# A change to a kernel

A Trainium2 kernel in raw Bass. Each change is traced through the code before it is run; then its result is given, and at the end why.

## The inputs

From the reference program:

~~~python
D_MODEL = 2048
BATCH = 1
SEQ = 256
DEPTH = 1
DEC_BATCH = 8
DEC_SEQ = 4
PAST_LEN = 2048
PAGE_SIZE = 128
MIX_A = D_MODEL // 2
MIX_B = D_MODEL - MIX_A
A_HEAD = 64
A_HEADS = MIX_A // A_HEAD
A_DECAY_RANK = 64
A_ICL_RANK = 64
A_GATE_RANK = 128
A_GN_EPS = A_HEAD * 1e-5
B_HEADS = 4
B_DV = MIX_B // B_HEADS
B_DQK = B_DV // 2
B_CONV = 4
B_CHUNK = 64
PEER_HEADS = 8
PEER_NKEYS = 128
PEER_NEXP = PEER_NKEYS * PEER_NKEYS
PEER_DKEY = 256
PEER_TOPK = 16
PEER_BLOCK = 128
NORM_EPS = 1e-6
A_SHIFT_COLS = 3 * MIX_A + A_DECAY_RANK + A_ICL_RANK + A_GATE_RANK
B_QK_COLS = 2 * B_HEADS * B_DQK
B_REST_COLS = 2 * MIX_B + 2 * B_HEADS
N_IN = A_SHIFT_COLS + B_QK_COLS + B_REST_COLS
A_SPLITS = (MIX_A, 2 * MIX_A, 3 * MIX_A, 3 * MIX_A + A_DECAY_RANK, 3 * MIX_A + A_DECAY_RANK + A_ICL_RANK)
B_SPLITS = (MIX_B, 2 * MIX_B, 2 * MIX_B + B_HEADS)
kernel_name = 'hybrid_rwkv7_mlstm_peer_step'
~~~

The reference program's inputs, by name, type and shape:

~~~text
x_prompt: float32 [1, 256, 2048]
x_sample: float32 [8, 4, 2048]
c_prompt: float32 [1, 2048]
c_sample: float32 [8, 2048]
state_rwkv_shift: float32 [1, 8, 3328]
state_rwkv_wkv: float32 [1, 8, 16, 64, 64]
state_mlstm_conv: float32 [1, 8, 3, 1024]
state_mlstm_C: float32 [1, 8, 4, 128, 256]
state_mlstm_n: float32 [1, 8, 4, 128]
state_mlstm_m: float32 [1, 8, 4]
w_ada: float32 [1, 2048, 12288]
b_ada: float32 [1, 12288]
norm_mix_g: float32 [1, 2048]
w_in: float32 [1, 2048, 6408]
a_mu: float32 [1, 3328]
a_w0: float32 [1, 1024]
a_w2: float32 [1, 64, 1024]
a_a0: float32 [1, 1024]
a_a2: float32 [1, 64, 1024]
a_g2: float32 [1, 128, 1024]
a_kk: float32 [1, 1024]
a_ka: float32 [1, 1024]
a_rk: float32 [1, 16, 64]
a_lnw: float32 [1, 1024]
a_lnb: float32 [1, 1024]
b_conv_w: float32 [1, 4, 1024]
b_conv_b: float32 [1, 1024]
b_ig_bias: float32 [1, 4]
b_fg_bias: float32 [1, 4]
b_norm_g: float32 [1, 1024]
w_out: float32 [1, 2048, 2048]
norm_ffn_g: float32 [1, 2048]
peer_wq: float32 [1, 2048, 2048]
peer_keys: float32 [1, 2, 8, 128, 128]
peer_u: float32 [1, 16384, 2048]
peer_v: float32 [1, 16384, 2048]
w_ada_final: float32 [2048, 4096]
b_ada_final: float32 [4096]
norm_final_g: float32 [2048]
~~~

## The kernel

This version passes the check below. Parts that the changes do not touch are left out, as marked.

~~~python
import math
from contextlib import ExitStack
import numpy as np
import concourse.bass as bass
from concourse import mybir
F32 = mybir.dt.float32
F32R = mybir.dt.float32r
U32 = mybir.dt.uint32
ALU = mybir.AluOpType
ACT = mybir.ActivationFunctionType
AX = mybir.AxisListType
P = 128
D = 2048
KT = D // P
TP, NB, TS = 256, 8, 4
SM = NB * TS
N = TP + SM
NS = NB + 1
MIX = D // 2
MT = MIX // P
AH, AHD = 16, 64
SHIFT = 3 * MIX + 256
AT = SHIFT // P
BH, DQK, DV = 4, 128, 256
# ... lines 25 to 30 left out
def columns(sizes):
    at, out = 0, {}
    for name, n in sizes:
        out[name] = (at, n)
        at += n
    return out, at
CST0, CST0_N = columns([("ident", P), ("ones", P), ("iota", P)])
LEVELS = 7
CST1, CST1_N = columns([
    ("blk", P), ("level", LEVELS * P), ("strict", P), ("incl", P), ("slevel", 2 * SM), ("sstrict", SM), ("sincl", SM),
    ("seq", NB), ("wreset", N), ("breset", N), ("mreset", N), ("sel", BH * P), ("fold", 16), ("seqcol", NB * SM)])
PRM, PRM_N = columns([
    ("mu", AT), ("w0", MT), ("a0", MT), ("kk", MT), ("ka", MT), ("rk", MT), ("lnw", MT), ("lnb", MT),
    ("convw", CONV * MT), ("convb", MT), ("bnorm", MT), ("gmix", KT), ("gffn", KT), ("gfin", KT),
    ("bada", 8 * KT), ("gatebias", 1), ("eps", 1), ("gneps", 1), ("zero", 1)])
ARENA = 53208
RING_SLOTS = 4
M_CST0 = 0
M_MODS = M_CST0 + CST0_N
M_PRM = M_MODS + 8 * KT * NS
M_RING = (M_PRM + PRM_N + 7) // 8 * 8
# ... lines 52 to 58 stand in the diff
M_YMIX = M_ADAS + D
M_H = M_YMIX + KT * N
M_Q = M_H + KT * N
QUARTER = NK // 4
M_HI2 = M_BASE
M_H2 = M_HI2 + 2 * D
# ... lines 65 to 113 left out
    def link(self, ins):
        self.n = self.n + 1
        ins.then_inc(self.sem, 1)
        self.eng.wait_ge(self.sem, self.n)
def build(nc, T):
    ctx = ExitStack()
    with ctx:
        kept = ctx.enter_context(nc.sbuf_tensor("kept", [P, M_BASE], F32))
        staged = ctx.enter_context(nc.sbuf_tensor("staged", [P, ARENA - M_BASE], F32))
        ps = [ctx.enter_context(nc.psum_tensor(f"bank{i}", [P, 512], F32)) for i in range(8)]
        sems = {}
        def S(name):
            if name not in sems:
                sems[name] = ctx.enter_context(nc.semaphore(name))
            return sems[name]
        def words(at, *dims, rows=P, first=0):
            mem, at = (kept, at) if at < M_BASE else (staged, at - M_BASE)
            v = mem[first:first + rows, at:at + math.prod(dims)]
            if len(dims) > 1:
                names = "abcd"[:len(dims)]
                v = v.rearrange(f"p ({' '.join(names)}) -> p {' '.join(names)}", **dict(zip(names[1:], dims[1:])))
            return v
        def cst0(name, rows=P):
# ... lines 137 to 139 left out
        def prm(name, i=None, n=1, rows=P, first=0):
            at, size = PRM[name]
            return words(M_PRM + at + (i or 0), n if i is not None else size, rows=rows, first=first)
        def aux(name, *dims, rows=P):
            return words(M_AUX + AUX[name][0], *(dims or (AUX[name][1],)), rows=rows)
        def over(v, axis, n):
            v = v.unsqueeze(axis)
            return v.broadcast_to([n if i == axis else d for i, d in enumerate(v.shape)])
        ident, ones, iota = cst0("ident"), cst0("ones"), cst0("iota")
        blk = cst1("blk")
        mods = words(M_MODS, 8, KT, NS)
        SH_A, SC_A, G_A, SH_C, SC_C, G_C, SH_F, SC_F = range(8)
# ... lines 152 to 155 left out
        hT = words(M_H, KT, N)
        xT = words(M_Q, KT, N)
        xsq = words(M_Q + KT * N, KT, N)
        rms = words(M_Q + 2 * KT * N, 2, N)
        gain = words(M_Q + 2 * KT * N + 2 * N, KT, NS)
# ... lines 161 to 164 left out
        ZQS = ZQW + 5
        zq = words(q0, 2, ZQS)
        conv = words(q0 + 2 * ZQS, 2, ZQS)
# ... lines 168 to 177 left out
        q4 = q3 + MT * NS * 3 + AT * NS + NS
        ZXW = TP + 1 + NB * 5
# ... lines 180 to 192 left out
        DW = TP + P + SM
        dd = words(q0, 2, DW)
        qw = words(q0 + 2 * DW, 2, SM)
        assert 2 * DW + 2 * SM <= 4 * ZQS
# ... lines 197 to 203 stand in the diff
        q10 = q8 + 2 * N + BH * NS
        cring = words(M_H, 2, NB, DV)
        za = ARENA - (2 * MT + 2) * N
        assert q10 <= za, (q10, za)
# ... lines 208 to 224 left out
        cen_s = words(m2 + 3 * MT * CH, MT, NB)
        m3 = m2 + 3 * MT * CH + MT * NB
# ... lines 227 to 232 left out
        gram = words(M_H, HG, 4, L)
        Ti = words(m1 + flat, HG, L)
        Tt = words(m1 + flat + HG * L, HG, L)
        X = words(M_AUX + AUX["w2"][0], HG, L)
# ... lines 237 to 243 stand in the diff
        Ti_s = words(m1 + flat, HG, SM, rows=SM)
        Tt_s = words(m1 + flat + HG * L, HG, SM, rows=SM)
        X_s = words(M_AUX + AUX["w2"][0], HG, SM, rows=SM)
        masked_s = words(M_AUX + AUX["a2"][0], HG, SM, rows=SM)
        W_s = words(M_AUX + AUX["a2"][0], HW, rows=SM)
        SA_s = words(M_AUX + AUX["a2"][0] + HW, HW, rows=SM)
        wkv_s = words(M_Q, MT, NB, AHD)
        bk_s = words(m3 + 2 * MT * AHD, HW, rows=2 * SM)
        bk_rows = [words(m3 + 2 * MT * AHD, HW, rows=SM, first=SM * q) for q in range(2)]
        sam = words(M_Q + MT * NB * AHD, 4, NB, AHD, rows=2 * SM)
        sam_rows = [words(M_Q + MT * NB * AHD, 4, NB, AHD, rows=SM, first=SM * q) for q in range(2)]
# ... lines 255 to 291 left out
        gain3 = words(M_ACTS + 2 * KT * N + 2 * N, KT, NS)
# ... lines 293 to 301 left out
        ring_lo = parts("ring_lo", M_RING, RING_SLOTS, D)
        hi_front = [parts("hi_front0", M_ADAS, D), parts("hi_front1", q5, D)]
        hi_peer = parts("hi_peer", M_HI2, 2, D)
        h_hi, h_lo = parts("h_hi", q5 + D, KT, N), parts("h_lo", M_H, KT, N)
        assert q5 + D + KT * N <= za
        y_hi, y_lo = parts("y_hi", m_yhi, KT, N), parts("y_lo", M_YMIX, KT, N)
        h2_hi, h2_lo = parts("h2_hi", M_H2HI, KT, N), parts("h2_lo", M_H2, KT, N)
        act_hi, act_lo = parts("act_hi", M_VACT, 2, 2, N), parts("act_lo", M_VACT + 4 * N, 2, 2, N)
# ... lines 310 to 319 stand in the diff
        SEG = QUARTER
        segments = [("u", 0), ("u", 1), ("v", 0), ("u", 2), ("v", 1), ("u", 3), ("v", 2), ("v", 3)]
        n_end = n_p + len(segments) * SEG
        landed = [S(f"slot{i}_landed") for i in range(RING_SLOTS)]
        used = S("weights_used")
# ... lines 325 to 331 stand in the diff
        def hi_slot(n):
            return hi_front[n % 2] if n < n_ada1 else hi_peer[:, n % 2]
        class Inverse:
            def __init__(self, it):
# ... lines 336 to 341 left out
                self.t_sum = (4 * (LEVELS - 2) + 2) * prompt + sample
                self.t_added = (4 * (LEVELS - 1) + 2) * prompt + 3 * sample
            def each(self, eng, middle, last):
                if self.levels > 2:
# ... lines 346 to 352 stand in the diff
            def load(n, src, i=0, wait=True):
                if wait:
                    sp.wait_ge(used, i * RING_SLOTS + (n - RING_SLOTS + 1))
                sp.dma_start(ring[n % RING_SLOTS], src).then_inc(landed[n % RING_SLOTS], 16)
            def ada(j):
                part = ada_order[j]
                w, at = (T["w_ada"], part * D) if part < 6 else (T["w_adaf"], (part - 6) * D)
                for kt in range(KT):
                    n = (n_ada0 + j * KT if j < 2 else n_ada1 + (j - 2) * KT) + kt
                    load(n, w[kt * P:(kt + 1) * P, at:at + D], wait=n >= RING_SLOTS)
            def tiles(n, src, count, at=0):
                with sp.Fori(0, count // RING_SLOTS) as i:
                    for j in range(RING_SLOTS):
                        load(n + j, src[bass.ds(i * RING_SLOTS + (at + j), 1)].rearrange("o p c -> (o p) c"), i)
            def load_gates(q, i, slot):
                sp.wait_ge(S("gates_applied"), i * 2 + (8 * (q - 1) + slot + 1))
                at = bass.ds(i * (2 * CHUNK * QUARTER) + slot * CHUNK * QUARTER, CHUNK * QUARTER)
# ... lines 370 to 379 stand in the diff
            tiles(n_q, T["w_q"], KT)
            v_dram = T["peer_v"].rearrange("(a b) d -> b a d", b=NK)
            for s, (what, q) in enumerate(segments):
                n0 = n_p + s * SEG
# ... lines 384 to 386 left out
                if what == "u" and q < 2:
                    tiles(n0, T["peer_u"], SEG, q * QUARTER)
                elif what == "u":
                    with sp.Fori(0, SEG // 8) as i:
                        for j in range(8):
                            load(n0 + j, T["peer_u"][bass.ds(i * 8 + (q * QUARTER + j), 1)].rearrange("o p c -> (o p) c"),
# ... lines 393 to 395 left out
                else:
                    for half in range(2):
                        with sp.Fori(0, SEG // 16) as i:
                            for j in range(8):
                                n = n0 + half * SEG // 2 + j
                                src = v_dram[bass.ds(i * 16 + (q * QUARTER + 2 * j), 2), :,
                                             half * D // 2:(half + 1) * D // 2]
                                sp.wait_ge(used, i * 8 + (n - RING_SLOTS + 1))
# ... lines 404 to 407 left out
            for half in range(2):
                sp.wait_ge(S("y_done"), half + 1)
                sp.wait_ge(S("y_done_act"), half + 1)
                sp.dma_start(T["y"][:, half * 8:(half + 1) * 8], yn[:, half * 8:(half + 1) * 8]).then_inc(S("y_stored"), 16)
            sp.wait_ge(S("y_stored"), 32)
        @block.gpsimd
        def _(pool):
            for name, count in (("z_free", 2), ("zq_free", 2), ("zx_free", 2), ("out_free", 2), ("q_free", 2),
# ... lines 416 to 421 stand in the diff
                pool.dma_start(T["c_p"][h], c_out[:, h % 2]).then_inc(S(f"cp_stored{h % 2}"), 16)
            def lo(n, i=0):
                for c in range(2):
                    cols = slice(c * D // 2, (c + 1) * D // 2)
                    pool.wait_ge(S("hi_ready"), i * 8 + (2 * dense_index(n) + c + 1))
                    pool.tensor_tensor(ring_lo[:, n % RING_SLOTS, cols], ring[n % RING_SLOTS][:, cols],
                                       hi_slot(n)[:, cols].bitcast(F32), ALU.subtract).then_inc(S("lo_ready"), 1)
            def lo_tiles(n, count):
                with pool.Fori(0, count // RING_SLOTS) as i:
# ... lines 431 to 439 stand in the diff
                pool.dma_start(cring[:, h % 2], T["c0"][h]).then_inc(S(f"c_landed{h % 2}"), 16)
                if h >= 1:
                    store_c(h - 1)
                if h == 1:
                    pool.dma_start(T["m_all"], mo).then_inc(S("small_stored"), 16)
                    pool.dma_start(T["conv_all"], cvo).then_inc(S("small_stored"), 16)
                    pool.dma_start(T["shift_all"], sho).then_inc(S("small_stored"), 16)
            store_c(BH - 1)
            pool.wait_ge(S("c_new"), BH)
            pool.dma_start(T["n_all"], n_out).then_inc(S("small_stored"), 16)
# ... lines 450 to 454 left out
            pool.dma_start(T["wkv_p"], state).then_inc(S("wkv_stored"), 16)
            pool.dma_start(wkv_s, T["wkv0"]).then_inc(S("wkv_landed"), 16)
            pool.wait_ge(S("wkv_new"), MT)
            pool.dma_start(T["wkv_s"], wkv_s).then_inc(S("wkv_stored"), 16)
            pool.wait_ge(S("wkv_stored"), 32)
            pool.wait_ge(S("gated"), MT)
            pool.dma_start(x1, T["x"]).then_inc(S("x_again"), 16)
            pool.dma_start(keys, T["keys"]).then_inc(S("keys_landed"), 16)
# ... lines 463 to 466 left out
        def _(pe):
            def matmul(out, lhsT, rhs, start=True, stop=True):
                return pe.matmul(out, lhsT, rhs, start=start, stop=stop)
            def turn(out, in_):
                return pe.transpose(out, in_, ident[0:in_.shape[0], 0:in_.shape[0]])
            def norm_sum(sq, first, bank, parts, step=0):
                for kt in range(parts):
                    if kt == 0 or step:
                        pe.wait_ge(S("squares"), first + kt * step)
# ... lines 476 to 482 left out
            def ada_quarter(j, quarter):
                if quarter == 0 and j > 0:
                    if j != 2:
                        ada_turn(j - 1)
                    pe.wait_ge(S("mods_raw"), j)
                for kt in range(4 * quarter, 4 * quarter + 4):
# ... lines 489 to 494 left out
                    mm.then_inc(used, 1)
# ... lines 496 to 499 left out
            def dense(n, hi, lo, i, bank, split=None):
                w_hi, w_lo = hi_slot(n), ring_lo[:, n % RING_SLOTS]
                for kt in range(KT):
                    if kt % 8 == 0:
                        pe.wait_ge(S("lo_ready"), i * 8 + (2 * dense_index(n) + kt // 8 + 1))
                        if split:
                            pe.wait_ge(S("act_split"), 2 * split - 1 + kt // 8)
                    cols = slice(kt * P, (kt + 1) * P)
                    for e, (w, a) in enumerate(((w_hi, hi), (w_hi, lo), (w_lo, hi))):
                        mm = matmul(ps[bank][:, 0:N], w[:, cols], a[:, kt, :], kt == 0 and e == 0,
                                    kt == KT - 1 and e == 2)
                mm.then_inc(used, 1)
# ... lines 512 to 517 left out
            for q in range(4):
                ada_quarter(0, q)
            pe.wait_ge(S("const_in"), 48)
            norm_sum(xsq, 1, 0, KT)
# ... lines 522 to 546 stand in the diff
                if u >= 2:
                    pe.wait_ge(S("bc_done"), u - 1)
                matmul(ps[2 + u % 2][:, 0:N], cst1("sel", BH, P, rows=BH)[:, h, :],
                       row["em" if q else "mx"]).then_inc(S("bc_ready"), 1)
# ... lines 551 to 571 left out
            for h in range(BH):
# ... lines 573 to 605 left out
                for u in range(NS):
                    if u >= 3 or h > 0:
                        pe.wait_ge(S("upd_used"), h * NS + u - 2)
# ... lines 609 to 615 left out
                pe.wait_ge(S("upd_used"), (h + 1) * NS)
# ... lines 617 to 625 left out
            def head_sums(src, ready, made, taken):
                pe.wait_ge(S(ready), 1)
# ... lines 628 to 769 left out
            for f in range(MT):
# ... lines 771 to 774 left out
                matmul(ps[f % 2][:, 0:N], blk, tn[:, f % 2, :]).then_inc(S("var_sum"), 1)
                matmul(ps[2 + f % 2][:, 0:N], aux("g2")[:, f * P:(f + 1) * P], low[:, 1, :]).then_inc(S("gate_sum"), 1)
# ... lines 777 to 809 left out
            def u_segment(s, q):
                n0 = n_p + s * SEG
# ... lines 812 to 817 left out
            def v_tile(n, i, first, last, taken):
# ... lines 819 to 832 left out
                mm.then_inc(used, 1)
            def v_segment(s, q):
                n0 = n_p + s * SEG
# ... lines 836 to 862 left out
        def _(act):
            chain = Chain(act, S("act_step"))
            eps = prm("eps", 0)
            def activate(out, in_, func, **kw):
                return act.activation(out, in_, func, **kw)
            def copy(out, in_):
                return act.activation(out, in_, ACT.Copy)
            def root(out, in_, scale, bias):
                return act.activation(out, in_, ACT.Sqrt, bias=bias, scale=scale)
            def norm_root(roots, c, bank):
# ... lines 873 to 879 stand in the diff
                ins.then_inc(done, 1)
            def affine_split(dst, dst_hi, gains, shift, c):
                for half in range(2):
                    affine(dst, gains, shift, c, half, S("h_ready_act"))
                    for ready in ("h_ready", "h_ready_act"):
                        act.wait_ge(S(ready), 2 * (c - 1) + half + 1)
                    split_hi(dst, dst_hi, half)
            def ada_take(j):
                act.wait_ge(used, (n_ada0 + (j + 1) * KT) if j < 2 else (n_ada1 + (j - 1) * KT))
# ... lines 889 to 891 left out
            def ada_store(j):
                act.wait_ge(S("ada_turned"), j + 1)
                copy(mods[:, ada_order[j]].rearrange("p k s -> p (k s)"), ps[4][:, 0:KT * NS]).then_inc(S("mods_raw"), 1)
# ... lines 895 to 902 left out
            def hi(n, i=0):
                act.wait_ge(landed[n % RING_SLOTS], (i + (n // RING_SLOTS + 1)) * 16)
                if n >= n_z + 2:
                    act.wait_ge(used, i * 4 + (n - 1))
                for c in range(2):
                    cols = slice(c * D // 2, (c + 1) * D // 2)
                    copy(hi_slot(n)[:, cols], ring[n % RING_SLOTS][:, cols]).then_inc(S("hi_ready"), 1)
            def split_hi(src, dst, half):
                copy(dst[:, half * 8:(half + 1) * 8], src[:, half * 8:(half + 1) * 8]).then_inc(S("act_hi"), 1)
            act.dma_start(craw, T["c"]).then_inc(S("cond_in"), 16)
            act.dma_start(words(M_PRM, PRM_N), T["prm"]).then_inc(S("const_in"), 16)
            act.dma_start(words(M_CST0, CST0_N), T["cst0"]).then_inc(S("const_in"), 16)
# ... lines 915 to 925 stand in the diff
            act.wait_ge(S("x_in"), 32)
            for kt in range(KT):
                ins = activate(xsq[:, kt, :], xT[:, kt, :], ACT.Square)
            ins.then_inc(S("squares"), 1)
            ada_take(0)
            norm_root(rms, 1, 0)
            ada_store(0)
            ada_take(1)
# ... lines 934 to 948 stand in the diff
                    copy(zqs[:, j % 2, :, 0:3],
                         conv0[:, bass.ds(i * 4 + j, 1)].rearrange("p o b t -> p (o b) t")).then_inc(S("zq_full"), 1)
                    act.wait_ge(S("conv_ready"), i * 4 + (j + 1))
# ... lines 952 to 964 stand in the diff
            chain.link(activate(row["t"], row["t"], ACT.Exp, scale=-1.0))
            activate(row["t"], row["t"], ACT.Ln, bias=ones[0:BH, 0:1]).then_inc(S("row_ln"), 1)
            act.wait_ge(S("row_done"), 1)
            activate(row["em"], row["m"], ACT.Exp, scale=-1.0)
            activate(row["ws"], row["ws"], ACT.Exp)
            activate(row["wi"][:, 0:SM], row["wi"][:, 0:SM], ACT.Exp).then_inc(S("row_exp"), 1)
# ... lines 971 to 979 stand in the diff
                src = shift0[:, n] if isinstance(i, int) else shift0[:, bass.ds(i * 4 + n, 1)].rearrange("p o b -> p (o b)")
                copy(zxs[:, j % 2, :, 0], src).then_inc(S("zx_full"), 1)
            with act.Fori(0, 6) as i:
# ... lines 983 to 986 left out
            act.wait_ge(S("zx_free"), AT + 2)
            activate(low[0:64, 0, :], low[0:64, 0, :], ACT.Tanh)
            activate(low[:, 1, :], low[:, 1, :], ACT.Sigmoid).then_inc(S("low_ready"), 1)
# ... lines 990 to 992 left out
            for h in range(BH):
                ada_more(1)
                act.wait_ge(S("d_ready"), h + 1)
                activate(dd[:, 0, 0:TP + P], dd[:, 0, 0:TP + P], ACT.Exp, scale=-1.0)
                activate(dd[0:SM, 0, TP + P:DW], dd[0:SM, 0, TP + P:DW], ACT.Exp, scale=-1.0).then_inc(S("d_exp"), 1)
                ada_more(1)
                act.wait_ge(S("num_used"), h + 1)
                activate(hsq, hh, ACT.Square).then_inc(S("hsq_ready"), 1)
# ... lines 1001 to 1008 left out
            for f in range(MT):
                for q, dst, bias in ((0, lg, "w0"), (1, B, "a0")):
                    act.wait_ge(S("low_sum"), 2 * f + q + 1)
                    activate(dst[:, f, :], ps[2 * q + f % 2][:, 0:N], ACT.Sigmoid, bias=prm(bias, f)).then_inc(S("low_used"), 1)
            ada_more(1)
            act.wait_ge(S("kk_ready"), 1)
            activate(bonus, kk, ACT.Square).then_inc(S("kksq_ready"), 1)
            for f in range(MT):
                act.wait_ge(S("kk_sum"), f + 1)
                root(bonus[:, f, :], ps[f % 4][:, 0:N], 1.0, prm("zero", 0)).then_inc(S("kk_root"), 1)
            act.wait_ge(S("logs_ready"), 1)
            activate(words(m2, 3 * MT * CH + MT * NB), words(m2, 3 * MT * CH + MT * NB), ACT.Exp)
            activate(t1, t1, ACT.Exp).then_inc(S("before_ready"), 1)
            act.wait_ge(S("a_done"), 1)
            chain.link(activate(t1, lg, ACT.Exp))
            activate(lg, lg, ACT.Exp, scale=-1.0).then_inc(S("decays_ready"), 1)
# ... lines 1025 to 1052 left out
            for f in range(MT):
# ... lines 1054 to 1056 left out
                activate(tn[:, f % 2, :], ymix[:, f, :], ACT.Square).then_inc(S("ysq_ready"), 1)
                act.wait_ge(S("var_sum"), f + 1)
                root(hrt[:, f % 2, :], ps[f % 2][:, 0:N], 1.0 / AHD, prm("gneps", 0)).then_inc(S("var_root"), 1)
# ... lines 1060 to 1066 left out
            with act.Fori(0, KT // 4) as i:
                for j in range(4):
                    act.wait_ge(used, i * 4 + (n_wo + j + 1))
# ... lines 1070 to 1072 left out
            with act.Fori(0, KT // 4) as i:
                for j in range(4):
                    act.wait_ge(used, i * 4 + (n_q + j + 1))
# ... lines 1076 to 1083 left out
            for s, (what, q) in enumerate(segments):
                n0 = n_p + s * SEG
                if s == 1:
                    act.wait_ge(S("gate_arg"), 1)
                    activate(best, best, ACT.Exp).then_inc(S("gate_exp"), 1)
                bodies = SEG // 4 - (s == len(segments) - 1)
                def tile(i, j, ahead=True):
                    act.wait_ge(used, i * 4 + (n0 + j + 1))
# ... lines 1092 to 1117 left out
            for kt in range(KT):
                act.wait_ge(S("out_taken"), 48 + kt + 1)
                activate(ysq[:, kt, :], xo[:, kt, :], ACT.Square).then_inc(S("squares"), 1)
            norm_root(rms3, 3, 0)
            for half in range(2):
                affine(yn, gain3, SH_F, 3, half, S("y_done_act"))
        @block.vector
        def _(dve):
# ... lines 1126 to 1128 left out
            stt = dve.scalar_tensor_tensor
            def ts(out, in_, s1, s2, op0, op1=None):
                if op1 is None:
                    return dve.tensor_scalar(out, in_, s1, None, op0)
                return dve.tensor_scalar(out, in_, s1, s2, op0, op1)
            def add_bias(first, count):
                m = mods[:, first:first + count].rearrange("p m k s -> p (m k) s")
                link(tt(m, m, over(prm("bada", first * KT, count * KT), 2, NS), ALU.add))
            def norm(src, dst, roots, gains, shift, scale, g, c, done):
                link(stt(out=gains, in0=mods[:, scale], scalar=1.0, in1=over(prm(g), 2, NS), op0=ALU.add, op1=ALU.mult))
                dve.wait_ge(S("norm_root"), c)
                link(dve.reciprocal(roots[:, 1, :], roots[:, 0, :]))
# ... lines 1141 to 1147 stand in the diff
                    link(tt(s_, s_, over(gains[:, kts, 1:], 3, TS), ALU.mult))
                    tt(s_, s_, over(mods[:, shift, kts, 1:], 3, TS), ALU.add).then_inc(done, 1)
            def split_lo(src, hi, dst, c):
# ... lines 1151 to 1166 stand in the diff
            dve.wait_ge(S("pads_ready"), 2)
            for is_k in range(2):
                scale = 1.0 if is_k == 0 else DQK ** -0.5
                for j in range(4):
# ... lines 1171 to 1174 left out
                    wcol = [prm("convw", tap * MT + n) for tap in range(CONV)]
                    dve.tensor_copy(cvo[:, n], z[:, TP:TP + 7 * NS].rearrange("p (b t) -> p b t", t=7)[:, :, 0:3])
                    link(ts(conv[:, 0, 0:CW], z[:, 0:CW], wcol[0], prm("convb", n), ALU.mult, ALU.add))
                    for tap in range(1, CONV):
                        ins = stt(out=conv[:, 0, 0:CW], in0=z[:, tap:tap + CW], scalar=wcol[tap], in1=conv[:, 0, 0:CW],
                                  op0=ALU.mult, op1=ALU.add)
                        if tap < CONV - 1:
                            link(ins)
                    ins.then_inc(S("conv_ready"), 1)
                    dve.wait_ge(S("sig_ready"), n + 1)
                    stt(out=qk[:, n, 0:TP], in0=conv[:, 0, 0:TP], scalar=scale, in1=conv[:, 1, 0:TP], op0=ALU.mult, op1=ALU.mult)
# ... lines 1186 to 1191 stand in the diff
            dve.wait_ge(S("row_ln"), 1)
            link(stt(out=row["f"], in0=row["f"], scalar=0.0, in1=row["t"], op0=ALU.min, op1=ALU.subtract))
            link(dve.tensor_tensor_scan(row["b"], cst1("breset", rows=BH), row["f"], 0.0, ALU.mult, ALU.add))
            link(tt(row["g"], row["i"], row["b"], ALU.subtract))
            link(dve.tensor_copy(row["g2"], row["g"]))
            ts(row["g2"][:, 0:1], row["g"][:, 0:1], 0.0, None, ALU.max)
            link(tt(row["g2"][:, TP:N:TS], row["g"][:, TP:N:TS], aux("m0", rows=BH), ALU.max))
            link(dve.tensor_tensor_scan(row["mx"], cst1("mreset", rows=BH), row["g2"], 0.0, ALU.add, ALU.max))
            tt(row["m"], row["b"], row["mx"], ALU.add)
            ts(row["ws"][:, 0:TP], row["g"][:, 0:TP], row["mx"][:, TP - 1:TP], None, ALU.subtract)
            tt(samp(row["ws"]), samp(row["g"]), over(row["mx"][:, TP + 3:N:TS], 2, TS), ALU.subtract)
            link(tt(row["wi"][:, 0:SM].rearrange("p (b t) -> p b t", t=TS), over(aux("m0", rows=BH), 2, TS),
                    samp(row["mx"]), ALU.subtract))
            dve.tensor_copy(mo, row["m"][:, TP - 1:N:TS]).then_inc(S("row_done"), 1)
            zxs = zx[:, :, TP + 1:ZXW].rearrange("p s (b t) -> p s b t", t=5)
            zds = zd[:, 0, TP:ZXW - 1].rearrange("p (b t) -> p b t", t=5)
            def shift_z(i, j, n, dst, at):
# ... lines 1209 to 1251 left out
            n0 = aux("n0", BH, NB)
            for h in range(BH):
# ... lines 1254 to 1263 left out
                tt(kwm, over(ktok_s[:, h, :], 1, NB), over(cst1("seq", rows=SM), 2, P), ALU.mult).then_inc(S("kwm_ready"), 1)
# ... lines 1265 to 1276 left out
                tt(hh[:, 1, :], ps[2][:, 0:N], rec[:, 0, :], ALU.mult).then_inc(S("num_used"), 1)
                if h >= 2:
                    dve.wait_ge(S(f"cp_stored{h % 2}"), 16)
                for u in range(NS):
                    dve.wait_ge(S("upd_ready"), h * NS + u + 1)
# ... lines 1282 to 1292 left out
                dve.wait_ge(S("upd_used"), (h + 1) * NS)
# ... lines 1294 to 1306 left out
            tt(kk, k, over(prm("kk"), 2, N), ALU.mult).then_inc(S("kk_ready"), 1)
# ... lines 1308 to 1337 left out
            tt(bonus, bonus, over(prm("rk"), 2, N), ALU.mult).then_inc(S("rk_ready"), 1)
# ... lines 1339 to 1348 left out
            for it in range(2 * CH + 2):
# ... lines 1350 to 1380 left out
                def add_bank(dst, q, bank):
                    tt(dst[:, heads(q), :], dst[:, heads(q), :],
                       ps[bank][0:w, 0:inv.per * w].rearrange("p (h t) -> p h t", h=inv.per), ALU.add).then_inc(S("t_added"), 1)
# ... lines 1384 to 1395 left out
                for q in range(inv.halves):
                    tt(tt_[:, heads(q)], tt_[:, heads(q)], mk[:, heads(q)], ALU.add).then_inc(S("t_added"), 1)
# ... lines 1398 to 1402 left out
                if not sample:
# ... lines 1404 to 1407 left out
                    if c == 0:
                        link(tt(state[:, fs], src, fresh, ALU.mult))
                        tt(state_c[:, fs], state[:, fs], over(cen[:, 0, fs, 1], 2, AHD), ALU.mult).then_inc(S("state_step"), 1)
                    else:
# ... lines 1412 to 1414 left out
                        tt(state[:, fs], state[:, fs], tmp, ALU.add).then_inc(S("state_step"), 1)
                else:
                    dve.wait_ge(S("sa_copied"), it + 1)
                    for j in range(4):
# ... lines 1419 to 1431 left out
                        tt(s_f, s_f, over(cen_s[:, f, :], 2, AHD), ALU.mult).then_inc(S("wkv_new"), 1)
            for f in range(MT):
                dve.wait_ge(S("mean_sum"), f + 1)
                stt(out=ymix[:, f, :], in0=ps[f % 4][:, 0:N], scalar=-1.0 / AHD, in1=ymix[:, f, :], op0=ALU.mult,
                    op1=ALU.add).then_inc(S("centred"), 1)
# ... lines 1437 to 1451 left out
            dve.wait_ge(S("mods_raw"), 8)
# ... lines 1453 to 1457 left out
            with dve.Fori(0, KT // 4) as i:
                chain.n = i * 8 + base
                for j in range(4):
                    dve.wait_ge(used, i * 4 + (n_wo + j + 1))
# ... lines 1462 to 1465 left out
                    gated_add(ps[j % 2], at(x1), ga[:, 0:1], ga[:, 1:NS], xt_s).then_inc(S("out_free"), 1)
                    dve.wait_ge(S("out_free"), i * 4 + (j + 3))
                    link(tt(square, at(x1), at(x1), ALU.mult))
                    tt(sums, sums, square, ALU.add).then_inc(S("squares"), 1)
# ... lines 1470 to 1529 left out
            def hot_rows(i, j, e):
# ... lines 1531 to 1537 left out
                tt(hot2[:, e], over(iota, 1, HOT_TOKENS), over(i2, 2, NK), ALU.is_equal).then_inc(S("hot_ready"), 1)
# ... lines 1539 to 1552 left out
            def split_acts(n, q, at, i=0):
                dve.wait_ge(used, i * 4 + (n - 1))
# ... lines 1555 to 1558 left out
            def v_acts(s, q):
                n0 = n_p + s * SEG
                if s != 7:
                    split_acts(n0, q, 0)
                for half in range(2):
# ... lines 1564 to 1581 left out
                    for dt in range(8):
# ... lines 1583 to 1587 left out
                        else:
                            dve.wait_ge(used, n1 + SEG // 2)
# ... lines 1590 to 1621 left out
def tiled(w):
    c = w.shape[1] // P
    return np.ascontiguousarray(w.reshape(KT, P, c, P).transpose(2, 1, 0, 3)).reshape(c, P, D)
# ... lines 1625 to 1627 left out
def kernel(x_prompt, x_sample, c_prompt, c_sample, state_rwkv_shift, state_rwkv_wkv, state_mlstm_conv,
           state_mlstm_C, state_mlstm_n, state_mlstm_m, w_ada, b_ada, norm_mix_g, w_in, a_mu, a_w0, a_w2,
           a_a0, a_a2, a_g2, a_kk, a_ka, a_rk, a_lnw, a_lnb, b_conv_w, b_conv_b, b_ig_bias, b_fg_bias,
           b_norm_g, w_out, norm_ffn_g, peer_wq, peer_keys, peer_u, peer_v, w_ada_final, b_ada_final,
# ... lines 1632 to 1634 left out
    f = np.float32
    A = lambda a: np.asarray(a)
    c0, c1 = constants()
    prm = np.zeros((P, PRM_N), f)
    def vec(name, a):
        at, n = PRM[name]
        prm[:, at:at + n] = A(a).reshape(n, P).T
    for name, a in (("mu", a_mu), ("w0", a_w0), ("a0", a_a0), ("kk", a_kk), ("ka", a_ka), ("rk", a_rk), ("lnw", a_lnw),
                    ("lnb", a_lnb), ("convw", b_conv_w), ("convb", b_conv_b), ("bnorm", b_norm_g),
                    ("gmix", norm_mix_g), ("gffn", norm_ffn_g), ("gfin", norm_final_g)):
        vec(name, a)
    vec("bada", np.concatenate([A(b_ada)[0], A(b_ada_final)]))
    at = PRM["gatebias"][0]
    prm[0:BH, at] = A(b_ig_bias)[0]
    prm[32:32 + BH, at] = A(b_fg_bias)[0]
# ... lines 1650 to 1659 stand in the diff
    x = np.concatenate([A(x_prompt)[0], A(x_sample).reshape(SM, D)])
    c = np.concatenate([A(c_prompt), A(c_sample)])
# ... lines 1662 to 1668 stand in the diff
        "w2": w2, "a2": a2, "g2": A(a_g2)[0],
        "shift0": by_tile(A(state_rwkv_shift)[0]).reshape(P, -1),
        "conv0": A(state_mlstm_conv)[0].reshape(NB, 3, MT, P).transpose(3, 2, 0, 1).reshape(P, -1),
        "wkv0": A(state_rwkv_wkv)[0].reshape(NB, MT, 2, AHD, AHD).transpose(2, 4, 1, 0, 3).reshape(P, MT, NB, AHD),
        "c0": A(state_mlstm_C)[0].transpose(1, 2, 0, 3),
        "n0": A(state_mlstm_n)[0].transpose(2, 1, 0).reshape(P, -1),
        "m0": A(state_mlstm_m)[0].T,
    }
    nc = bacc.Bacc("TRN2", target_bir_lowering=False, num_devices=1)
    arrays, T = {}, {}
    for name, a in ins.items():
        arrays[f"in_{name}"] = np.ascontiguousarray(a)
        T[name] = nc.dram_tensor(f"in_{name}", a.shape, F32, kind="ExternalInput").ap()
    for name, shape in OUTS.items():
        T[name] = nc.dram_tensor(f"out_{name}", shape, F32, kind="ExternalOutput").ap()
    build(nc, T)
    res = run_bass_kernel_spmd(nc, [arrays], core_ids=[0]).results[0]
    o = {name: res[f"out_{name}"] for name in OUTS}
    y = o["y"].transpose(2, 1, 0).reshape(N, D)
    shift = o["shift_all"].transpose(2, 1, 0).reshape(NS, SHIFT)
    conv = o["conv_all"].transpose(2, 3, 1, 0).reshape(NS, 3, MIX)
# ... lines 1690 to 1696 left out
    return tuple(np.ascontiguousarray(a) for a in out)
~~~

## The check

Each version is built for the chip and then run in the instruction-level simulator with its race detector on. The run must end, and the outputs must be finite and agree with the reference within bounds. A version can fail by a data race, a semaphore race, a deadlock, NaN or inf, wrong values, a read of memory that it has not written, or a refusal by the build. The simulator fills memory that was never written with NaN and refuses most reads of bytes that still belong to an earlier tile. The race detector takes semaphore waits and drains, with what follows from them, as order. Queue order serves between TensorE's matmuls and transposes, except in the row-tile case below; on another engine it does not order a compute instruction's write after an earlier compute instruction's read, whatever the distance. It also counts as data races, when nothing orders them, two engines on one PSUM bank and 32-partition quadrant, reads included; two matmuls from different row tiles of one tiling mode into one bank and quadrant; and two Pool instructions in which different Q7 cores both read or both write the same 16 partitions, the cores being counted from each operand's start partition. A wait on an engine's compute instruction covers its earlier compute instructions. Most reads of SBUF or PSUM bytes last written under another tensor's name are refused, padding included.

## Change 1, to the kernel above

~~~diff
--- before.py
+++ after.py
@@ -52,7 +52,7 @@
 M_BASE = M_RING + RING_SLOTS * D
 M_CST1 = M_BASE
 M_SILC = M_CST1 + (CST1_N + 7) // 8 * 8
-AUX, AUX_N = columns([("n0", NB * BH), ("m0", NB), ("conv", MT * NB * 3), ("shift", AT * NB), ("wg", KT * 36),
+AUX, AUX_N = columns([("n0", NB * BH), ("m0", NB), ("conv", MT * NB * 3), ("shift", AT * NB), ("rows", KT * 36),
                       ("w2", MIX), ("a2", MIX), ("g2", MIX)])
 M_AUX = M_SILC + KT * 32
 M_ADAS = M_AUX + (AUX_N + 7) // 8 * 8
@@ -197,7 +197,7 @@
         kwm = words(q4, NB, P, rows=SM)
         assert NB * P <= 4 * (ZXW + 1)
         hsq = words(q2, 2, N)
-        hh = words(M_AUX + AUX["wg"][0], 2, N)
+        hh = words(M_AUX + AUX["rows"][0], 2, N)
         c_out = words(M_H + 2 * NB * DV, 2, DV)
         rec = words(q8, 2, N)
         n_out = words(q8 + 2 * N, BH, NS)
@@ -237,7 +237,7 @@
         masked = words(M_AUX + AUX["a2"][0], HG, L)
         W = words(M_AUX + AUX["a2"][0], HW)
         SA = words(M_AUX + AUX["a2"][0] + HW, HW)
-        tn = words(M_AUX + AUX["wg"][0], 2, N)
+        tn = words(M_AUX + AUX["rows"][0], 2, N)
         hrt = words(M_H, 2, N)
         gram_s = words(M_H, HG, 4, SM, rows=SM)
         azm = words(M_H + HG * 4 * SM, HG, NB, SM)
@@ -310,10 +310,10 @@
         def samp(v):
             names = " ".join("xyz"[:len(v.shape) - 2])
             return v[..., TP:N].rearrange(f"p {names} (b t) -> p {names} b t", t=TS)
-        ADA_TILES, Z_TILES = KT, 2 * AT - 2
+        ADA_TILES, Z_TILES = KT, 51
         n_ada0 = 0
         n_z = n_ada0 + 2 * ADA_TILES
-        n_ada1 = n_z + 50
+        n_ada1 = n_z + Z_TILES
         n_wo = n_ada1 + 6 * ADA_TILES
         n_q = n_wo + KT
         n_p = n_q + KT
@@ -325,7 +325,7 @@
         def arrived(eng, n, i=0):
             eng.wait_ge(landed[n % RING_SLOTS], (i + (n // RING_SLOTS + 1)) * 16)
         def dense_index(n):
-            return n - n_z if n < n_ada1 else n - n_wo + 50
+            return n - n_z if n < n_ada1 else n - n_wo + Z_TILES
         def acts_split_n(n):
             s = (n - n_p) // SEG
             return SEG * sum(what == "v" for what, _ in segments[:s]) + (n - n_p) % SEG
@@ -346,7 +346,7 @@
                     with eng.Fori(1, self.levels - 1) as i:
                         middle(i)
                 last(self.levels - 1)
-        ada_order = [SH_A, SC_A, G_A, SH_C, SC_C, G_C, SH_F, SC_F]
+        ada_order = [SC_A, SH_A, G_A, SH_C, SC_C, G_C, SH_F, SC_F]
         block = ctx.enter_context(nc.Block())
         @block.sync
         def _(sp):
@@ -370,10 +370,11 @@
                 sp.dma_start(gates_in[slot], gates_dram[q - 1][:, at]).then_inc(S(f"gates_in{slot}"), 16)
             for j in range(2):
                 ada(j)
-            tiles(n_z, T["w_in"], 24, AT)
-            tiles(n_z + 24, T["w_in"], 24)
+            load(n_z, T["w_in"][2 * AT - 2])
+            tiles(n_z + 1, T["w_in"], 24, AT)
+            tiles(n_z + 25, T["w_in"], 24)
             for j in range(2):
-                load(n_z + 48 + j, T["w_in"][24 + j])
+                load(n_z + 49 + j, T["w_in"][24 + j])
             for j in range(2, 8):
                 ada(j)
             tiles(n_wo, T["w_out"], KT)
@@ -416,6 +417,10 @@
                                 ("hot_done", 3), ("gelu_done", 4), ("gates_copied", 3), ("gates_stored0", 16),
                                 ("gates_stored1", 16), ("g_mul", 2), ("gates_applied", 2)):
                 pool.sem_inc(S(name), count)
+            for name, src, dst in (("n0", T["n0"], aux("n0")), ("m0", T["m0"], aux("m0", rows=BH)),
+                                   ("conv", T["conv0"], aux("conv")), ("shift", T["shift0"], aux("shift")),
+                                   ("w2", T["w2"], aux("w2")), ("a2", T["a2"], aux("a2")), ("g2", T["g2"], aux("g2"))):
+                pool.dma_start(dst, src).then_inc(S("aux_in"), 16)
             def store_c(h):
                 pool.wait_ge(S("c_new"), h + 1)
                 pool.dma_start(T["c_s"][h], cring[:, h % 2]).then_inc(S(f"c_stored{h % 2}"), 16)
@@ -431,9 +436,9 @@
                     for j in range(RING_SLOTS):
                         lo(n + j, i)
             lo_tiles(n_z, 48)
-            for j in range(48, 50):
+            for j in range(48, 51):
                 lo(n_z + j)
-            pool.wait_ge(used, n_z + 50)
+            pool.wait_ge(used, n_z + Z_TILES)
             for h in range(BH):
                 if h >= 2:
                     pool.wait_ge(S(f"c_stored{h % 2}"), 16)
@@ -522,25 +527,18 @@
             for q in range(4):
                 ada_quarter(1, q)
             ada_turn(1)
-            pe.wait_ge(S("aux_in"), 128)
-            wg = aux("wg", KT, 36)
-            for half in range(2):
-                pe.wait_ge(S("h_ready"), half + 1)
-                pe.wait_ge(S("h_ready_act"), half + 1)
-                for kt in range(half * 8, (half + 1) * 8):
-                    mm = matmul(ps[2][0:36, 0:N], wg[:, kt, :], hT[:, kt, :], kt == 0, kt == KT - 1)
-                mm.then_inc(S("gates_ready"), 1)
+            dense(n_z, h_hi, h_lo, 0, 2, 1)
             with pe.Fori(0, 6) as i:
                 for j in range(4):
                     pe.wait_ge(S("z_free"), i * 4 + (j + 1))
-                    dense(n_z + j, h_hi, h_lo, i, j % 2, 1)
+                    dense(n_z + 1 + j, h_hi, h_lo, i, j % 2, 1)
             with pe.Fori(0, 6) as i:
                 for j in range(4):
                     pe.wait_ge(S("z_free"), i * 4 + (24 + j + 1))
-                    dense(n_z + 24 + j, h_hi, h_lo, i, j % 2, 1)
+                    dense(n_z + 25 + j, h_hi, h_lo, i, j % 2, 1)
             for j in range(2):
                 pe.wait_ge(S("z_free"), 48 + j + 1)
-                dense(n_z + 48 + j, h_hi, h_lo, 0, j % 2, 1)
+                dense(n_z + 49 + j, h_hi, h_lo, 0, j % 2, 1)
             pe.wait_ge(S("row_exp"), 1)
             for u in range(2 * BH):
                 q, h = u // BH, u % BH
@@ -873,7 +871,7 @@
                 act.wait_ge(S("square_sum"), c)
                 root(roots[:, 0, :], ps[bank][:, 0:N], 1.0 / D, eps).then_inc(S("norm_root"), 1)
             def affine(dst, gains, shift, c, half, done):
-                act.wait_ge(S("xn_ready"), 2 * (c - 1) + half + 1)
+                act.wait_ge(S("xn_ready"), 2 * (c - 2) + half + 1)
                 for kt in range(half * 8 + 1, half * 8 + 8, 2):
                     ins = activate(dst[:, kt, 0:TP], dst[:, kt, 0:TP], ACT.Identity, bias=mods[:, shift, kt, 0:1],
                                    scale=gains[:, kt, 0:1])
@@ -915,11 +913,6 @@
             act.dma_start(words(M_CST1, CST1_N), T["cst1"]).then_inc(S("const_in"), 16)
             for half in range(2):
                 act.dma_start(xT[:, half * 8:(half + 1) * 8], T["x"][:, half * 8:(half + 1) * 8]).then_inc(S("x_in"), 16)
-            for name, src, dst in (("n0", T["n0"], aux("n0")), ("m0", T["m0"], aux("m0", rows=BH)),
-                                   ("conv", T["conv0"], aux("conv")), ("shift", T["shift0"], aux("shift")),
-                                   ("wg", T["w_g"], aux("wg")), ("w2", T["w2"], aux("w2")), ("a2", T["a2"], aux("a2")),
-                                   ("g2", T["g2"], aux("g2"))):
-                act.dma_start(dst, src).then_inc(S("aux_in"), 16)
             act.wait_ge(S("cond_in"), 16)
             activate(csig, craw, ACT.Sigmoid).then_inc(S("cond_sig"), 1)
             act.wait_ge(S("const_in"), 48)
@@ -934,15 +927,24 @@
             ada_store(1)
             hi(n_z)
             hi(n_z + 1)
-            affine_split(hT, h_hi, gain, SH_A, 1)
-            act.wait_ge(S("aux_in"), 128)
+            act.wait_ge(S("shift_ready"), 1)
+            for half in range(2):
+                for kt in range(half * 8 + 1, half * 8 + 8, 2):
+                    ins = activate(hT[:, kt, 0:TP], hT[:, kt, 0:TP], ACT.Identity, bias=mods[:, SH_A, kt, 0:1])
+                ins.then_inc(S("h_ready_act"), 1)
+                for ready in ("h_ready", "h_ready_act"):
+                    act.wait_ge(S(ready), half + 1)
+                split_hi(hT, h_hi, half)
+            act.wait_ge(S("aux_in"), 112)
+            act.wait_ge(used, n_z + 1)
+            hi(n_z + 2)
             zqs = zq[:, :, TP + 3:ZQW].rearrange("p s (b t) -> p s b t", t=7)
             conv0 = aux("conv", MT, NB, 3)
             act.wait_ge(S("pads_ready"), 2)
             with act.Fori(0, 2) as i:
                 for j in range(4):
-                    act.wait_ge(used, i * 4 + (n_z + j + 1))
-                    hi(n_z + j + 2, i)
+                    act.wait_ge(used, i * 4 + (n_z + 1 + j + 1))
+                    hi(n_z + 1 + j + 2, i)
                     act.wait_ge(S("zq_free"), i * 4 + (j + 1))
                     copy(zq[:, j % 2, 3:TP + 3], ps[j % 2][:, 0:TP])
                     copy(zqs[:, j % 2, :, 3:7], ps[j % 2][:, TP:N].rearrange("p (b t) -> p b t", t=TS)).then_inc(S("z_free"), 1)
@@ -952,13 +954,13 @@
                     activate(conv[:, 1, 0:TP + 56], conv[:, 0, 0:TP + 56], ACT.Sigmoid).then_inc(S("sig_ready"), 1)
             with act.Fori(0, 2) as i:
                 for j in range(4):
-                    act.wait_ge(used, i * 4 + (n_z + 8 + j + 1))
-                    hi(n_z + 8 + j + 2, i)
+                    act.wait_ge(used, i * 4 + (n_z + 9 + j + 1))
+                    hi(n_z + 9 + j + 2, i)
                     copy(bv[:, bass.ds(i * 4 + j, 1)].rearrange("p o n -> p (o n)"), ps[j % 2][:, 0:N]).then_inc(S("z_free"), 1)
             with act.Fori(0, 2) as i:
                 for j in range(4):
-                    act.wait_ge(used, i * 4 + (n_z + 16 + j + 1))
-                    hi(n_z + 16 + j + 2, i)
+                    act.wait_ge(used, i * 4 + (n_z + 17 + j + 1))
+                    hi(n_z + 17 + j + 2, i)
                     activate(ymix[:, bass.ds(i * 4 + (MT + j), 1)].rearrange("p o n -> p (o n)"), ps[j % 2][:, 0:N],
                              ACT.Sigmoid).then_inc(S("z_free"), 1)
             act.wait_ge(S("row_abs"), 1)
@@ -971,9 +973,9 @@
             zxs = zx[:, :, TP + 1:ZXW].rearrange("p s (b t) -> p s b t", t=5)
             shift0 = aux("shift", AT, NB)
             def take_z(i, j, n):
-                act.wait_ge(used, i * 4 + (n_z + 24 + n + 1))
+                act.wait_ge(used, i * 4 + (n_z + 25 + n + 1))
                 if n < 24:
-                    hi(n_z + 24 + n + 2, i)
+                    hi(n_z + 25 + n + 2, i)
                 act.wait_ge(S("zx_free"), i * 4 + (n + 1))
                 copy(zx[:, j % 2, 1:TP + 1], ps[j % 2][:, 0:TP])
                 copy(zxs[:, j % 2, :, 1:5], ps[j % 2][:, TP:N].rearrange("p (b t) -> p b t", t=TS)).then_inc(S("z_free"), 1)
@@ -1141,7 +1143,7 @@
                 for half in range(2):
                     kts = slice(half * 8, (half + 1) * 8)
                     tt(dst[:, kts], src[:, kts], over(roots[:, 1, :], 1, 8), ALU.mult).then_inc(S("xn_ready"), 1)
-                    dve.wait_ge(S("xn_ready"), 2 * (c - 1) + half + 1)
+                    dve.wait_ge(S("xn_ready"), 2 * (c - 2) + half + 1)
                     for kt in range(half * 8, (half + 1) * 8, 2):
                         ts(dst[:, kt, 0:TP], dst[:, kt, 0:TP], gains[:, kt, 0:1], mods[:, shift, kt, 0:1], ALU.mult, ALU.add)
                     s_ = samp(dst[:, kts])
@@ -1151,16 +1153,34 @@
                 for half in range(2):
                     kts = slice(half * 8, (half + 1) * 8)
                     dve.wait_ge(S("act_hi"), 2 * (c - 1) + half + 1)
-                    if c == 1:
-                        dve.wait_ge(S("gates_ready"), half + 1)
                     tt(dst[:, kts], src[:, kts], hi[:, kts].bitcast(F32), ALU.subtract).then_inc(S("act_split"), 1)
             dve.wait_ge(S("cond_sig"), 1)
             link(dve.memset(silc, 0.0))
             tt(silc[:, :, 0:NS], craw, csig, ALU.mult).then_inc(S("cond_ready"), 1)
+            dve.wait_ge(S("norm_root"), 1)
+            link(dve.reciprocal(rms[:, 1, :], rms[:, 0, :]))
+            for half in range(2):
+                kts = slice(half * 8, (half + 1) * 8)
+                ins = tt(hT[:, kts], xT[:, kts], over(rms[:, 1, :], 1, 8), ALU.mult)
+            link(ins)
+            dve.wait_ge(S("mods_raw"), 1)
+            add_bias(SC_A, 1)
+            link(stt(out=gain, in0=mods[:, SC_A], scalar=1.0, in1=over(prm("gmix"), 2, NS), op0=ALU.add, op1=ALU.mult))
+            for kt in range(KT):
+                ts(hT[:, kt, 0:TP], hT[:, kt, 0:TP], gain[:, kt, 0:1], None, ALU.mult)
+            link(tt(samp(hT), samp(hT), over(gain[:, :, 1:], 3, TS), ALU.mult))
             dve.wait_ge(S("mods_raw"), 2)
-            add_bias(0, 2)
-            norm(xT, hT, rms, gain, SH_A, SC_A, "gmix", 1, S("h_ready"))
+            m = mods[:, SH_A]
+            tt(m, m, over(prm("bada", SH_A * KT, KT), 2, NS), ALU.add).then_inc(S("shift_ready"), 1)
+            dve.wait_ge(S("shift_ready"), 1)
+            for half in range(2):
+                kts = slice(half * 8, (half + 1) * 8)
+                for kt in range(half * 8, (half + 1) * 8, 2):
+                    ts(hT[:, kt, 0:TP], hT[:, kt, 0:TP], mods[:, SH_A, kt, 0:1], None, ALU.add)
+                s_ = samp(hT[:, kts])
+                tt(s_, s_, over(mods[:, SH_A, kts, 1:], 3, TS), ALU.add).then_inc(S("h_ready"), 1)
             split_lo(hT, h_hi, h_lo, 1)
+            dve.wait_ge(used, n_z)
             dve.memset(zq, 0.0).then_inc(S("pads_ready"), 1)
             dve.memset(zx, 0.0).then_inc(S("pads_ready"), 1)
             CW = TP + 56
@@ -1186,6 +1206,7 @@
                     c4 = [conv[:, e, TP + 3:TP + 3 + 56].rearrange("p (b t) -> p b t", t=7)[:, :, 0:TS] for e in range(2)]
                     stt(out=qk[:, n, TP:N].rearrange("p (b t) -> p b t", t=TS), in0=c4[0], scalar=scale, in1=c4[1],
                         op0=ALU.mult, op1=ALU.mult).then_inc(S("zq_free"), 1)
+            dve.wait_ge(used, n_z + 1)
             ts(row["i"], ps[2][0:BH, 0:N], prm("gatebias", 0, rows=BH), None, ALU.add)
             link(ts(row["f"], ps[2][32:32 + BH, 0:N], prm("gatebias", 0, rows=BH, first=32), None, ALU.add))
             stt(out=row["t"], in0=row["f"], scalar=-1.0, in1=row["f"], op0=ALU.mult, op1=ALU.max).then_inc(S("row_abs"), 1)
@@ -1650,10 +1671,10 @@
     prm[:, PRM["eps"][0]] = 1e-6
     prm[:, PRM["gneps"][0]] = AHD * 1e-5
     w_in0 = A(w_in)[0]
-    w_g = np.zeros((P, KT, 36), f)
-    gates = w_in0[:, 6400:6408].reshape(KT, P, 2 * BH).transpose(1, 0, 2)
-    w_g[:, :, 0:BH] = gates[:, :, 0:BH]
-    w_g[:, :, 32:36] = gates[:, :, BH:]
+    w_z = np.zeros((D, 51 * P), f)
+    w_z[:, 0:6400] = w_in0[:, 0:6400]
+    w_z[:, 6400:6400 + BH] = w_in0[:, 6400:6400 + BH]
+    w_z[:, 6432:6432 + BH] = w_in0[:, 6400 + BH:6408]
     w2, a2 = np.zeros((P, MIX), f), np.zeros((P, MIX), f)
     w2[0:64] = A(a_w2)[0]
     a2[64:128] = A(a_a2)[0]
@@ -1662,7 +1683,7 @@
     u = A(peer_u)[0].reshape(NK, NK, KT, P)
     ins = {
         "x": by_tile(x), "c": by_tile(c), "prm": prm, "cst0": c0, "cst1": c1,
-        "w_ada": A(w_ada)[0], "w_adaf": A(w_ada_final), "w_in": tiled(w_in0[:, 0:6400]), "w_g": w_g.reshape(P, -1),
+        "w_ada": A(w_ada)[0], "w_adaf": A(w_ada_final), "w_in": tiled(w_z),
         "w_out": tiled(A(w_out)[0]), "w_q": tiled(A(peer_wq)[0]),
         "peer_u": np.ascontiguousarray(u.transpose(1, 3, 2, 0)).reshape(NK, P, D), "peer_v": A(peer_v)[0],
         "keys": A(peer_keys)[0].transpose(3, 0, 1, 2).reshape(P, 2 * PH, NK),
~~~

### Trace

1. Hunks in order.
   - AUX renames `wg` to `rows` at the same size, and `hh` and `tn` follow it.
   - `Z_TILES` becomes 51, `n_ada1 = n_z + Z_TILES`, and `dense_index` uses 51.
   - `ada_order` starts SC_A, SH_A.
   - The sync queue loads `w_in[50]` as tile n_z, and the rest move up by one.
   - Pool issues seven aux DMAs (`aux_in` 112), runs `lo` for 51 tiles, then waits `used` n_z+51.
   - PE drops the `wg` matmuls for `dense(n_z, ..., 2, 1)` into bank 2; the z loops move by one.
   - `affine` and `norm` count `xn_ready` from c=2.
   - ACT loses the aux DMAs, adds shift-only activations, `shift_ready` and `hi(n_z + 2)`, and moves its indices by one.
   - DVE opens the first norm into early scaling and a late shift, waits `used` n_z, and reads gates after `used` n_z+1.
   - The host builds `w_z` of 51 tiles; `w_g` goes.

2. Constants: AT = 3328/128 = 26, so 2*AT-2 = 50. n_z = 32, n_ada1 = 83, n_wo = 179, n_q = 195, n_p = 211. `rows` holds 16*36 = 576 words, and `hh` and `tn` need 2*288 = 576. They fit exactly.

3. Host weights. `w_z` has 6528 columns, so `tiled` gives indices 0..50. Tile 50 has columns 6400..6403 at output partitions 0..3 and 6432..6435 at 32..35. DVE reads `ps[2][0:BH]` and `ps[2][32:32 + BH]`. These match, and the other columns are written zeros.

4. Loads. n=32 takes `w_in[50]` into slot 0 and waits `used` >= 29. `tiles(n_z + 1, ..., 24, AT)` gives n=33..56 from indices 26..49, slots 1,2,3,0. `tiles(n_z + 25, ..., 24)` gives n=57..80 from 0..23, and the last two are n=81, 82 from 24, 25. `ada(2)` begins at 83. For n=33 in trip i, `used` >= 4i+30 frees slot 1.

5. `hi` coverage on ACT. 32 and 33 come first, then 34 after `used` >= 33. Conv loop: i=0, j=0 waits `used` >= 34 and runs `hi(35)`; the last trip is 42. The bv loop gives 43..50, the sigmoid loop 51..58, and `take_z` n=0 gives 59 up to n=23 giving 82. That is 51 tiles, 102 increments of `hi_ready`. `lo_tiles(n_z, 48)` plus 48..50 also makes 51, and PE does 1+24+24+2 = 51. For tile n_wo, `dense_index` is 51, so the wait is 103, the next increment. The counts agree.

6. Does the start deadlock? PE `dense(32)` needs `lo_ready` 1, 2 and `act_split` 1, 2. ACT finishes both `split_hi` calls before its wait for `used` n_z+1, and `hi(32)` and `hi(33)` are earlier still. DVE's `split_lo` needs only `act_hi`. Pool's DMAs ahead of `lo` wait on nothing. `aux_in` gets 7*16 = 112, what ACT waits for. No cycle appears.

7. Removed PE waits: `aux_in`, `h_ready`, `h_ready_act`. PE reads `h_hi` and `h_lo` after `act_split`, which DVE raises after `act_hi`, itself after both ready semaphores. PE's later reads of `g2` and the like come after `z_free` increments that ACT issues beyond its `aux_in` wait. DVE's conv work comes after `zq_full` and `sig_ready` increments from ACT, beyond that same wait, so `m0` and `n0` are covered for DVE too.

8. Early `hT` writes. DVE now writes `hT` after `norm_root` 1 rather than `mods_raw` 2. Could `craw` or `csig` lie there? Their addresses are left out, yet `norm_root` follows `ada_take(0)`, which waits `used` >= 16, after PE has begun with silc, after `cond_ready`. Their readers are done. `xT` is likewise ordered by ACT's `x_in` wait before its squares.

9. DVE chain. The reciprocal is linked; two half `tt` writes follow, and `link(ins)` covers both. `mods_raw` 1 comes from `ada_store(0)`, which writes `mods[:, SC_A]`; `add_bias(SC_A, 1)` takes bada at 16..31. ACT's `ada_store(1)` writes SH_A, a disjoint slice. `gain` is linked, the `ts` calls touch prompt columns, and the linked `tt` touches sample columns. `mods_raw` 2 then guards SH_A; `prm("bada", 0, KT)` has i = 0, not None, so it gives 16 columns. `shift_ready` is waited by DVE and ACT, covering all earlier scaling. Same-engine dependences here are closed by semaphores.

10. Shift step. DVE writes even kt prompt columns and all sample columns; ACT writes odd kt prompt columns. `h_ready` 1, 2 and `h_ready_act` 1, 2 are both met before `split_hi`. The result (x*rms*gain)+shift equals the old formula. The samp shape [P,16,8,4] matches `over(gain[:, :, 1:], 3, TS)`.

11. Counts for c=2 and c=3. `xn_ready` waits are 1, 2 and then 3, 4, and the first norm no longer adds to it. `h_ready` for c=2 is 3, 4 after the two of c=1. `act_hi` and `act_split` still count from c=1.

12. Bank 2. `dense(n_z)` writes all 128 partitions, where 36 were written before. Any earlier ada reads by ACT precede `hi(32)` and so `lo_ready`. DVE reads it after `used` >= 33; the next printed PE write is `ps[2 + u % 2]` after `row_exp`, which follows `row_done`. The intervening z tiles use banks 0 and 1. No conflict.

13. Does zq's memset hit live data? PE's xsq reads precede `used` >= 32, DVE's xT reads are linked, and ACT's work lies before `act_hi`. Covered.

14. Parity moved: n_wo was 178, now 179, so `hi_peer` starts in slot 1, words 2048..4095 from M_BASE. CST1_N is 3064, so that slot covers silc (3064..3575) and the first 80 words of `rows` (4016..4095), while slot 0 covers `blk`. `hi(n_wo)` itself waits only `used` >= 178, while ada tile 178 may still read silc. `ada_take(7)` waits `used` >= 179; if it precedes `hi(n_wo)` on ACT, silc is safe. The first output-tile `hi` calls are in left-out lines, so this cannot be closed fully. For `tn`, ACT's wait on `var_sum` 8 covers PE's reads.

15. Other parity users: `hi_slot`, `ring`, `ring_lo` and `landed` all derive from n on every engine printed; banks derive from j. V-segment activation slots are partly left out. Pool's reload of M_H waits `used` n_z+51 = 83, after the last z dense.

16. Precision: gates now use three split products like all z columns, with the omitted lo*lo term small.

17. Weighing: no printed line gives a fault. The riskiest new access is PE's bank 2 gate tile read by DVE, closed by `dve.wait_ge(used, n_z + 1)`; the residual risk is the parity move in unseen lines. The forecast is a pass.

Verdict before the run: it passes the check (chance of passing: 80 in 100).

### Result

The version passed the check.

## Why change 1 passed

A near version deadlocked:

~~~text
DeadlockException: Deadlock detected!
simulate(): machine quiescent with 57 timeline(s) still parked — deadlock:
  core 0 I-12458: parked on SemWait { wait: SyncWait { sync_type: semaphore, id: 234, ant_name: Some("xn_ready"), wait_mode: sem_ge_imm, wait_value: Some(3), wait_reg: None }, receive_overhead_ns: 8 }
  core 0 I-14835: parked on SemWait { wait: SyncWait { sync_type: semaphore, id: 234, ant_name: Some("xn_ready"), wait_mode: sem_ge_imm, wait_value: Some(3), wait_reg: None }, receive_overhead_ns: 7 }
[cut]
~~~

From that version to this one:

~~~diff
--- before.py
+++ after.py
@@ -872,5 +872,5 @@
                 root(roots[:, 0, :], ps[bank][:, 0:N], 1.0 / D, eps).then_inc(S("norm_root"), 1)
             def affine(dst, gains, shift, c, half, done):
-                act.wait_ge(S("xn_ready"), 2 * (c - 1) + half + 1)
+                act.wait_ge(S("xn_ready"), 2 * (c - 2) + half + 1)
                 for kt in range(half * 8 + 1, half * 8 + 8, 2):
                     ins = activate(dst[:, kt, 0:TP], dst[:, kt, 0:TP], ACT.Identity, bias=mods[:, shift, kt, 0:1],
@@ -1144,5 +1144,5 @@
                     kts = slice(half * 8, (half + 1) * 8)
                     tt(dst[:, kts], src[:, kts], over(roots[:, 1, :], 1, 8), ALU.mult).then_inc(S("xn_ready"), 1)
-                    dve.wait_ge(S("xn_ready"), 2 * (c - 1) + half + 1)
+                    dve.wait_ge(S("xn_ready"), 2 * (c - 2) + half + 1)
                     for kt in range(half * 8, (half + 1) * 8, 2):
                         ts(dst[:, kt, 0:TP], dst[:, kt, 0:TP], gains[:, kt, 0:1], mods[:, shift, kt, 0:1], ALU.mult, ALU.add)
~~~

The first norm no longer calls `norm`. Its scaling of `hT` is written out and ordered by `link`, by `mods_raw` and by `shift_ready`, so its two `xn_ready` increments are gone. The next call, c=2, supplies the first two increments and c=3 the next two. `2 * (c - 2) + half + 1` asks for 1 and 2, then 3 and 4, exactly what has been added.

The near version kept `2 * (c - 1) + half + 1`. At c=2, half 0, DVE issues the `tt` that raises `xn_ready` to 1, then waits for 3 before it can issue another. ACT waits for 3 in `affine`. The message shows two instructions, I-12458 and I-14835, parked on `xn_ready` with value 3; likely these are the ACT and DVE waits, since the message prints no engine. The two changed lines are the only difference.

The other counts need no such shift. The written-out first norm still increments `h_ready` and `h_ready_act` twice each, and `split_hi` and `split_lo` still raise `act_hi` and `act_split` for c=1. The deciding rule comes from the code: a wait value must not exceed the increments that can precede it.

The trace in hindsight. Step 11 decided it: it recounted `xn_ready` as 1, 2, then 3, 4 and saw that the first norm adds nothing, while `h_ready`, `act_hi` and `act_split` still count from c=1. The last step, however, named the bank 2 gate tile as the riskiest access, not this count. Step 14 left open the parity move of n_wo from 178 to 179, because the first output-tile `hi` calls are in left-out lines; step 12 rested on "the next printed PE write". The pass settles both for this check, and for the chip neither. Step 8 could not see the addresses of `craw` and `csig`, which are left out, but its order holds through `cond_ready`.

To carry over. When one call of a helper shared through a running semaphore count is written out inline, recount every semaphore that the helper raises: shift the later waits only for those that the inline code increments a different number of times.
